# A change to a kernel

A Trainium2 kernel in Tile for eight cores. Each change is traced through the code before it is run; then its result is given, and at the end why.

## The inputs

From the reference program:

~~~python
D_MODEL = 1024
BATCH = 1
SEQ = 128
DEPTH = 2
DEC_BATCH = 1
DEC_SEQ = 512
PAST_LEN = 128
GRID_W = 64
POOL_WINDOWS = (2, 4, 8, 16)
POOL_GROUPS = 4
POOL_CH = D_MODEL // 16
POOL_WIDTH = POOL_GROUPS * POOL_CH
FNET_HEADS = 4
FNET_CH = D_MODEL // 16
FNET_WIDTH = FNET_HEADS * FNET_CH
ATTN_HEADS = 4
QK_DIM = D_MODEL // 16
V_DIM = 2 * QK_DIM
Q_WIDTH = ATTN_HEADS * 2 * QK_DIM
ATTN_WIDTH = ATTN_HEADS * V_DIM
IN_WIDTH = POOL_WIDTH + FNET_WIDTH + 2 * Q_WIDTH + ATTN_WIDTH
MIX_WIDTH = POOL_WIDTH + FNET_WIDTH + ATTN_WIDTH
IN_SPLITS = (POOL_WIDTH, POOL_WIDTH + FNET_WIDTH, POOL_WIDTH + FNET_WIDTH + Q_WIDTH, POOL_WIDTH + FNET_WIDTH + 2 * Q_WIDTH)
D_FF = 2816
N_MOD = 9
ROPE_BASE = 10000.0
ROPE_AXIS_DIM = QK_DIM // 2
Q_BLOCK = 128
ATTN_SCALE = QK_DIM ** -0.5
EPS = 1e-6
kernel_name = 'hybrid_pool_fourier_diffattn_prefix_step'
_drawn_inputs = setup_float32
def setup_float32(seed: int = 0) -> dict:
    key = jax.random.key(0)
    ks = jax.random.split(key, 25)
    def nrm(i, shape, s):
        return jax.random.normal(ks[i], shape, jnp.float32) * s
    return {
        'x_prompt': nrm(0, (BATCH, SEQ, D_MODEL), 1.0),
        'x_sample': nrm(1, (DEC_BATCH, DEC_SEQ, D_MODEL), 1.0),
        'cache_k': nrm(2, (DEC_BATCH, DEPTH, PAST_LEN, ATTN_HEADS, 2 * QK_DIM), 1.0),
        'cache_v': nrm(3, (DEC_BATCH, DEPTH, PAST_LEN, ATTN_HEADS, V_DIM), 1.0),
        'c': nrm(4, (DEC_BATCH, D_MODEL), 1.0),
        'c_ctx': nrm(5, (D_MODEL,), 1.0),
        'norm_g': 1.0 + nrm(6, (DEPTH, 3, D_MODEL), 0.1),
        'ada_w': nrm(7, (DEPTH, D_MODEL, N_MOD * D_MODEL), 0.5 * D_MODEL ** -0.5),
        'ada_b': nrm(8, (DEPTH, N_MOD * D_MODEL), 0.02),
        'ffn1_wi': nrm(9, (DEPTH, D_MODEL, 2 * D_FF), D_MODEL ** -0.5),
        'ffn1_wo': nrm(10, (DEPTH, D_FF, D_MODEL), D_FF ** -0.5),
        'ffn2_wi': nrm(11, (DEPTH, D_MODEL, 2 * D_FF), D_MODEL ** -0.5),
        'ffn2_wo': nrm(12, (DEPTH, D_FF, D_MODEL), D_FF ** -0.5),
        'w_in': nrm(13, (DEPTH, D_MODEL, IN_WIDTH), D_MODEL ** -0.5),
        'w_out': nrm(14, (DEPTH, MIX_WIDTH, D_MODEL), MIX_WIDTH ** -0.5),
        'q_norm_g': 1.0 + nrm(15, (DEPTH, QK_DIM), 0.1),
        'k_norm_g': 1.0 + nrm(16, (DEPTH, QK_DIM), 0.1),
        'lam_q1': nrm(17, (DEPTH, QK_DIM), 0.1),
        'lam_k1': nrm(18, (DEPTH, QK_DIM), 0.1),
        'lam_q2': nrm(19, (DEPTH, QK_DIM), 0.1),
        'lam_k2': nrm(20, (DEPTH, QK_DIM), 0.1),
        'attn_out_g': 1.0 + nrm(21, (DEPTH, V_DIM), 0.1),
        'pool_w': nrm(22, (DEPTH, POOL_GROUPS, POOL_CH, POOL_CH), POOL_CH ** -0.5),
        'pool_scale': 1.0 + nrm(23, (DEPTH, POOL_WIDTH), 0.1),
        'fnet_w': nrm(24, (DEPTH, FNET_HEADS, FNET_CH, FNET_CH), FNET_CH ** -0.5),
    }
def setup_float32(seed=0):
    import zlib
    import numpy as np
    out = dict(_drawn_inputs(seed))
    spreads = {}
    factors = {'q_norm_g': 5.733,
     'lam_q1': 8.0,
     'lam_k1': 7.757,
     'lam_q2': 2.868,
     'lam_k2': 8.0,
     'attn_out_g': 2.683,
     'pool_scale': 2.994}
    for name, (base, spread) in spreads.items():
        noise = np.random.default_rng([zlib.crc32(name.encode()), seed]).standard_normal(out[name].shape)
        drawn = base * np.exp(spread * noise) if base else spread * noise
        out[name] = jnp.asarray(drawn.astype(out[name].dtype))
    for name, factor in factors.items():
        out[name] = (out[name] * factor).astype(out[name].dtype)
    return out
def setup_inputs():
    return {k: jnp.asarray(v).astype(jnp.bfloat16) for k, v in setup_float32(0).items()}
~~~

## The kernel

This version passes the check below. Parts that the changes do not touch are left out, as marked.

~~~python
import math
import numpy as np
import ml_dtypes
import concourse.bass as bass
from concourse import mybir
from concourse.kernels.custom_comms.mesh import tile_mesh_allgather_device, tile_mesh_alltoall_device
BF = mybir.dt.bfloat16
F32 = mybir.dt.float32
ALU = mybir.AluOpType
ACTF = mybir.ActivationFunctionType
AX = mybir.AxisListType
GROUPS = [list(range(8))]
ALL = ("core_a", "core_b", "hbm")
D = 1024
FF = 2816
FC = FF // 8
EPS = 1e-6
SCALE = 64 ** -0.5
LAM_INIT = [0.8 - 0.6 * math.exp(-0.3 * l) for l in range(2)]
P_, S0, S1 = 0, 1, 2
STREAMS = [(512, 128, 1, 0), (0, 256, 2, 1), (256, 256, 2, 1)]
FT = [(0, 128), (128, 128), (256, 96)]
ADA = [(0, 16), (16, 48), (48, 72)]
def input_shard_spec():
    return {
        "x_prompt": (None, None, ALL),
        "x_sample": (None, None, ALL),
        "cache_k": (None, None, None, ("core_a", "core_b"), None),
        "cache_v": (None, None, None, ("core_a", "core_b"), None),
        "c": (None, ALL),
        "c_ctx": (ALL,),
# ... lines 32 to 37 left out
def _bf(a):
    return np.ascontiguousarray(np.asarray(a, dtype=np.float32).astype(ml_dtypes.bfloat16))
def _tables():
    inv = 1.0 / (10000.0 ** (np.arange(0, 32, 2, dtype=np.float64) / 32))
# ... lines 42 to 46 left out
    cos = np.tile(np.cos(ang), (2, 1))
    sin = np.tile(np.sin(ang), (2, 1))
# ... lines 49 to 54 left out
    def pool(L, w):
        i = np.arange(L)
        lo, hi = np.clip(i - w // 2, 0, L), np.clip(i + w // 2, 0, L)
        m = np.zeros((L, L))
        for a in range(L):
            m[a, lo[a]:hi[a]] = 1.0 / (hi[a] - lo[a])
        return m - np.eye(L)
    def dft(L):
        a = 2 * np.pi * (np.outer(np.arange(L), np.arange(L)) % L) / L
        return np.cos(a) / math.sqrt(L), np.sin(a) / math.sqrt(L)
    c64, s64 = dft(64)
    big = np.zeros((8, 128, 4, 1024))
    small = np.zeros((8, 128, 256))
    ac = np.zeros((8, 64, 128))
    for r in range(8):
        for L in (512, 128):
            if r < 4:
                m1, m2 = pool(L, (2, 4, 8, 16)[r]), np.zeros((L, L))
            else:
                m1, m2 = dft(L)
            both = np.concatenate([m1.T, m2.T], axis=1)
            if L == 512:
                big[r] = both.reshape(4, 128, 1024).transpose(1, 0, 2)
# ... lines 78 to 92 left out
    blk[64:, 1] = 1.0
    return dict(cos=_bf(cos), sin=_bf(sin), rotT=_bf(rot.T), big=_bf(big), small=_bf(small), ac=_bf(ac),
                mask=mask, sel=sel, blk=_bf(blk), ident=_bf(np.eye(128)))
def kernel(tc, ins, outs):
    nc = tc.nc
    V, S, P, T, SY = nc.vector, nc.scalar, nc.gpsimd, nc.tensor, nc.sync
    con = {k: nc.inline_tensor(v, name="tab_" + k) for k, v in _tables().items()}
    pid = nc.partition_id()
    ET = mybir.EngineType
    from contextlib import ExitStack
    with ExitStack() as es:
# ... lines 104 to 106 left out
        py = es.enter_context(tc.psum_pool(name="py", bufs=2))
        pm = es.enter_context(tc.psum_pool(name="pm", bufs=2))
        es.enter_context(tc.manual_schedule(engines={ET.PE, ET.Activation, ET.DVE, ET.SP, ET.Pool}))
        def wt(shape, name, dt=BF):
            return wp.tile(shape, dt, name=name)
        def at(shape, name, dt=BF, bufs=None):
            return ap.tile(shape, dt, name=name) if bufs is None else ap.tile(shape, dt, name=name, bufs=bufs)
        def zt():
            return pz.tile([128, 2, 512], F32, name="zt")
        def yt(shape=(128, 512), dt=F32):
            return py.tile(list(shape), dt, name="yt")
        def mt(shape=(128, 512), dt=F32):
            return pm.tile(list(shape), dt, name="mt")
        def bcast(dst, src, pattern, stream):
            tile_mesh_allgather_device(tc, dst, src, pattern, replica_groups=GROUPS, stream=stream)
        last = [None]
        def mm(*a, **k):
            last[0] = T.matmul(*a, **k)
        def spin(k, ps=None):
            ps = mt() if ps is None else ps
            for _ in range(k):
                T.matmul(ps[:], junk[:, 0:128], junk[:], start=True, stop=True)
        def small_load(out, in_):
            S.dma_start(out=out, in_=in_)
        def load(out, in_, gate=None):
            d = SY.dma_start(out=out, in_=in_)
            g = last[0] if gate is None else gate
            if g is not None and gate is not False:
                tc.add_manual_dep(d.ins, g.ins.name,
                                  mybir.DependencyInfo(mybir.DependencyClass.Sync, mybir.DependencyReason.DATA),
                                  reason="load order")
# ... lines 138 to 143 left out
        S.dma_start(out=cond_raw[:, 0:1], in_=ins["c_ctx"][:].rearrange("(p o) -> p o", o=1))
        S.dma_start(out=cond_raw[:, 1:2], in_=ins["c"][:, :].rearrange("o p -> p o"))
        adas = [[None] * 3 for _ in range(2)]
        def load_ada(l, g, gate=None):
            a, b = ADA[g]
            adas[l][g] = wp.tile([128, (b - a) * 128], BF, name=f"ada{g}")
            load(adas[l][g][:], ins["ada_w"][l, :, a * 128:b * 128], gate)
# ... lines 151 to 161 left out
        wi, wo = {}, {}
        def load_wi(l, which, j, gate=None):
            if j == 0:
                wi[l, which] = wt([128, 8, 2, FC], f"wi{which}")
            src = ins[f"ffn{which}_wi"]
            load(wi[l, which][:, :, j, :], src[l, :, bass.ds(pid * FC + j * FF, FC)].rearrange("(k p) f -> p k f", p=128),
                 gate)
        def load_wo(l, which, gate=None):
            o = wt([128, 3, D], f"wo{which}")
            so = ins[f"ffn{which}_wo"]
            load(o[:, 0:2, :], so[l, 0:256, :].rearrange("(k p) f -> p k f", p=128), gate)
            load(o[0:96, 2, :], so[l, 256:352, :], gate)
            wo[l, which] = o
# ... lines 175 to 184 left out
        ownm = [wt([128, 9, 2], f"ownm{l}", F32) for l in range(2)]
# ... lines 186 to 188 left out
        adrc = {}
        def ada_mm(l, g):
            a, b = ADA[g]
            n = (b - a) * 2
            ps = mt((128, n))
            for i in range(b - a):
                mm(ps[:, 2 * i:2 * i + 2], adas[l][g][:, i * 128:(i + 1) * 128], cond[:], start=True, stop=True)
            part = at([128, n], f"adpart{g}", F32, bufs=1)
            r = V.tensor_copy(part[:], ps[:])
            rc = at([128, 8, n], f"adrecv{g}", F32, bufs=1)
            bcast(rc[:], part[:], "R p f -> S p R f", "ada")
            adrc[l, g] = rc
            return r
        def ada_post(l, g):
            a, b = ADA[g]
            rc = adrc[l, g]
            mv = mods[l][:, a:b, :]
            r = V.tensor_reduce(mv.rearrange("p g c -> p (g c)"), rc[:].rearrange("p r f -> p f r"), axis=AX.X, op=ALU.add)
            V.tensor_tensor(mv, mv, adab[l][:, a:b].unsqueeze(2).to_broadcast([128, b - a, 2]), op=ALU.add)
            m0, m1 = a // 8, b // 8
            V.tensor_copy(ownm[l][:, m0:m1, :].unsqueeze(2),
                          mv.rearrange("p (m k) c -> p m k c", k=8)[:, :, bass.ds(pid, 1), :])
            for s in range(3):
                if m0 <= 3 * s + 1 < m1:
                    V.scalar_tensor_tensor(gmod[l][:, s, :], ownm[l][:, 3 * s + 1, :], 1.0,
                                           vec[:, 3 * l + s:3 * l + s + 1].to_broadcast([128, 2]), op0=ALU.add, op1=ALU.mult)
                if s != 1 and m0 <= 3 * s + 2 < m1:
                    V.tensor_scalar(ownm[l][:, 3 * s + 2, :], ownm[l][:, 3 * s + 2, :], 0.25, None, op0=ALU.mult)
            return r
        xT = wt([128, 640], "xT", F32)
        HO = [2, 0, 0]
        hT = [wt([128, 8, HO[i] + n + 2 * t], f"hT{i}") for i, (_, n, t, _c) in enumerate(STREAMS)]
        yrecv = [wt([128, 8, n], f"yrecv{i}") for i, (_, n, t, _c) in enumerate(STREAMS)]
        msgs, sqs = [None] * 3, [None] * 3
        def norm_sq(ci):
            c0, n, t, c = STREAMS[ci]
            msgs[ci] = at([128, n + 2 * t], f"msg{ci}", bufs=1)
            sqs[ci] = at([128, n], f"sq{ci}", bufs=1)
            S.activation(sqs[ci][:], xT[:, c0:c0 + n], ACTF.Square)
        def norm_msg(l, s, ci):
            c0, n, t, c = STREAMS[ci]
            return V.tensor_scalar(msgs[ci][:, 0:n], xT[:, c0:c0 + n], gmod[l][:, s, c:c + 1], None, op0=ALU.mult)
        def norm_ss(ci):
            c0, n, t, c = STREAMS[ci]
            ps = mt((128, t))
            for i in range(t):
                mm(ps[:, i:i + 1], sqs[ci][:, i * 128:(i + 1) * 128], ones[:], start=True, stop=True)
            hl = msgs[ci][:, n:n + 2 * t].rearrange("p (t j) -> p t j", j=2)
            V.tensor_copy(hl[:, :, 0], ps[:])
            V.tensor_tensor(hl[:, :, 1], ps[:], hl[:, :, 0], op=ALU.subtract)
        def norm_send(l, s, ci):
            if ci == P_:
                V.tensor_copy(hT[P_][:, :, 0:2], mods[l][:, 24 * s:24 * s + 8, :])
            bcast(hT[ci][:, :, HO[ci]:], msgs[ci][:], "R p f -> S p R f", f"h{ci}")
        def norm_a(l, s, ci):
            norm_sq(ci)
            norm_msg(l, s, ci)
        def norm_b(l, s, ci):
            norm_ss(ci)
            norm_send(l, s, ci)
        def newton(out, x, shape):
            I32 = mybir.dt.int32
            sh, a = at(shape, "nw_s", I32), at(shape, "nw_a", F32)
            V.tensor_scalar(sh[:], x[:].bitcast(I32), 1, None, op0=ALU.logical_shift_right)
            V.tensor_scalar(out[:].bitcast(I32), sh[:], -1, 0x5F3759DF, op0=ALU.mult, op1=ALU.add)
            for _ in range(2):
                V.scalar_tensor_tensor(a[:], out[:], -0.5, out[:], op0=ALU.mult, op1=ALU.mult)
                V.tensor_tensor(a[:], a[:], x[:], op=ALU.mult)
                V.scalar_tensor_tensor(out[:], a[:], 1.5, out[:], op0=ALU.add, op1=ALU.mult)
        def rstd_a(ci, dve=False, mix=False):
            _, n, t, _c = STREAMS[ci]
            ss = at([128, t], f"ss{ci}", F32)
            V.tensor_reduce(ss[:], hT[ci][:, :, HO[ci] + n:].rearrange("p r (t j) -> p t r j", j=2), axis=AX.XY,
                                op=ALU.add)
            V.tensor_scalar(ss[:], ss[:], 1.0 / D, EPS, op0=ALU.mult, op1=ALU.add)
            rb = at([128, t], f"rb{ci}")
            rs = at([128, t], f"rs{ci}", F32)
# ... lines 266 to 268 left out
            else:
                P.tensor_tensor(rb[:], ss[:], neghalf[:, 0:t], op=ALU.pow)
                if mix:
                    P.tensor_tensor(rs[:], ss[:], neghalf[:, 0:t], op=ALU.pow)
            return rs, rb
        def rstd_b(ci, rb, width):
            _, n, t, _c = STREAMS[ci]
            ps = mt((128, n))
            for i in range(t):
                mm(ps[:, i * 128:(i + 1) * 128], rb[:, i:i + 1].to_broadcast([128, 128]), ident[:], start=True, stop=True)
            rT = at([128, width], f"rT{ci}", bufs=1)
            S.activation(rT[:, 0:n], ps[:], ACTF.Copy)
            return rT
        cbs = {}
        def ffn(l, s, ci, first=False):
            c0, n, t, c = STREAMS[ci]
            which = 1 if s == 0 else 2
            w = wi[l, which]
            h = hT[ci]
            pr = ci == P_
            off = HO[ci]
            if pr:
                cbs[l, s] = wt([128, 3, 2, 2], f"cb{which}", F32)
            cb = cbs[l, s]
            _, rb = rstd_a(ci, first)
            rT = None
            gs, pend = [], []
            def wi_mm(z, j, f):
                f0, fm = FT[f]
                for k in range(8):
                    mm(z[0:fm, j, 0:off + n], w[:, k, j, f0:f0 + fm], h[:, k, 0:off + n], start=k == 0, stop=k == 7)
            def consume(f, z):
                f0, fm = FT[f]
                if pr:
                    V.tensor_copy(cb[0:fm, f, :, :], z[0:fm, :, 0:2])
                tt = at([128, 2, n], f"tt{ci}", bufs=3 if pr else 2)
                V.tensor_tensor(tt[0:fm], z[0:fm, :, off:off + n], rT[0:fm, 0:n].unsqueeze(1).to_broadcast([fm, 2, n]),
                                op=ALU.mult)
                g = at([128, n], f"g{ci}_{f}", bufs=1)
                nb = 3 if pr else 2
                x0, th = at([128, n], f"x0{ci}", F32, bufs=nb), at([128, n], f"th{ci}", F32, bufs=nb)
                S.activation(x0[0:fm], tt[0:fm, 0, :], ACTF.Identity, bias=cb[0:fm, f, 0, c:c + 1])
                S.activation(th[0:fm], x0[0:fm], ACTF.Tanh, scale=0.5)
                def gate():
                    V.scalar_tensor_tensor(x0[0:fm], th[0:fm], 1.0, x0[0:fm], op0=ALU.add, op1=ALU.mult)
                    V.scalar_tensor_tensor(g[0:fm], tt[0:fm, 1, :], cb[0:fm, f, 1, c:c + 1], x0[0:fm], op0=ALU.add,
                                           op1=ALU.mult)
                gs.append(g)
                pend.append(gate)
            if pr:
                for f in range(3):
                    z = yt()[:, 0:260].rearrange("p (j f) -> p j f", j=2)
                    for j in range(2):
                        wi_mm(z, j, f)
                    if f == 1:
                        rT = rstd_b(ci, rb, n)
                        consume(0, prev)
                        consume(1, z)
                        pend[0]()
# ... lines 328 to 348 left out
            snd = ap.tile([128, 8, n], BF, name=f"snd{ci}", tag=f"snd{ci}", bufs=1)
# ... lines 350 to 354 left out
            def yb(b, f):
                f0, fm = FT[f]
                for i in range(nd):
                    d = b * nd + i
                    mm(banks[b][:, i * n:(i + 1) * n], wo[l, which][0:fm, f, d * 128:(d + 1) * 128], gs[f][0:fm, :],
                       start=f == 0 and i == 0, stop=f == 2 and i == nd - 1)
            for b in range(len(banks)):
                yb(b, 0)
            if pr:
                yield
            for b in range(len(banks)):
                yb(b, 1)
            yield
            sv = [snd[:, b * nd:(b + 1) * nd, :].rearrange("p d f -> p (d f)") for b in range(len(banks))]
            if not pr:
                yb(2, 2)
                yb(3, 2)
                S.activation(snd[:, 4:8, :].rearrange("p d f -> p (d f)"), zy[:].rearrange("p a b -> p (a b)"), ACTF.Copy)
            yb(0, 2)
            S.activation(sv[0], banks[0], ACTF.Copy)
            yb(1, 2)
            V.tensor_copy(sv[1], banks[1])
            tile_mesh_alltoall_device(tc, yrecv[ci][:], snd[:], "R p S f -> S p R f", replica_groups=GROUPS, stream=f"h{ci}")
            yield
        fin = [wt([128, n], f"fin{i}") for i, (_, n, t, _c) in enumerate(STREAMS)]
        def residual(l, s, ci, y):
            c0, n, t, c = STREAMS[ci]
            dst = fin[ci][:] if l == 1 and s == 2 else xT[:, c0:c0 + n]
            V.scalar_tensor_tensor(dst, y, ownm[l][:, 3 * s + 2, c:c + 1], xT[:, c0:c0 + n], op0=ALU.mult, op1=ALU.add)
        def recv(l, s, ci):
            c0, n, t, c = STREAMS[ci]
            r = yrecv[ci]
            i = V.tensor_tensor(r[:, 0:4, :], r[:, 0:4, :], r[:, 4:8, :], op=ALU.add)
            V.tensor_tensor(r[:, 0:2, :], r[:, 0:2, :], r[:, 2:4, :], op=ALU.add)
            u1 = at([128, n], f"u1_{ci}", F32, bufs=1)
            V.tensor_tensor(u1[:], r[:, 0, :], r[:, 1, :], op=ALU.add)
            residual(l, s, ci, u1[:])
            return i
        def final(ci):
            c0, n, t, c = STREAMS[ci]
            tm = at([128, t, 128], f"tm{ci}", bufs=1)
            ps = mt((128, t, 128), BF)
            for i in range(t):
                T.transpose(ps[:, i, :], fin[ci][:, i * 128:(i + 1) * 128], ident[:])
            V.tensor_copy(tm[:], ps[:])
            full = ap.tile([128, t, 8, 128], BF, name=f"full{ci}", tag=f"snd{ci}", bufs=1)
            bcast(full[:], tm[:], "R p t f -> S p t R f", f"h{ci}")
            fv = full[:].rearrange("p t r f -> p t (r f)")
            if ci == P_:
                SY.dma_start(out=outs[0][0, :, :], in_=fv[:, 0, :])
            else:
                SY.dma_start(out=outs[1][0, c0:c0 + n, :].rearrange("(t p) f -> p t f", p=128), in_=fv)
        wqk, wvu, wuo, woo, kraw, vraw, polw, fnew, pscl = {}, {}, {}, {}, {}, {}, {}, {}, {}
        def load_win(l):
            a = wt([128, 8, 2, 128], "wqk_")
            b = wt([128, 8, 192], "wvu_")
            win = ins["w_in"]
            def cols(first, n, scale, sh=0):
                base = ((pid >> 1) & 3) * scale + first if sh else pid * scale + first
                return win[l, :, bass.ds(base, n)].rearrange("(k p) f -> p k f", p=128)
            load(a[:, :, 1, :], cols(1024, 128, 128, 1))
            load(a[:, :, 0, :], cols(512, 128, 128, 1))
            load(b[:, :, 0:128], cols(1536, 128, 128, 1))
            load(b[:, :, 128:192], cols(0, 64, 64))
            wqk[l], wvu[l] = a, b
        def load_small(l):
            kraw[l] = wt([128, 128], "kraw_")
            vraw[l] = wt([128, 128], "vraw_")
            small_load(kraw[l][:], ins["cache_k"][0, l, :, 0, :])
            small_load(vraw[l][:], ins["cache_v"][0, l, :, 0, :])
            polw[l] = wt([64, 64], "polw_")
            fnew[l] = wt([64, 64], "fnew_")
            pscl[l] = wt([64, 1], "pscl_")
            small_load(polw[l][:], ins["pool_w"][l, bass.ds(pid & 3, 1), :, :].rearrange("o c d -> (o c) d"))
            small_load(fnew[l][:], ins["fnet_w"][l, bass.ds(pid & 3, 1), :, :].rearrange("o c d -> (o c) d"))
            small_load(pscl[l][:], ins["pool_scale"][l, bass.ds((pid & 3) * 64, 64)].rearrange("(p o) -> p o", o=1))
        def load_wout(l):
            u = wt([64, 8, 128], "wuo_")
            o = wt([128, 4, 128], "woo_")
            load(u[:], ins["w_out"][l, 0:512, :].rearrange("(k p) f -> p k f", p=64))
            load(o[:], ins["w_out"][l, 512:1024, :].rearrange("(k p) f -> p k f", p=128))
            wuo[l], woo[l] = u, o
        cosT, sinT = wt([128, 512], "cosT"), wt([128, 512], "sinT")
        rotT, blk = wt([128, 128], "rotT"), wt([128, 2], "blk")
        big, small = wt([128, 4, 1024], "big"), wt([128, 256], "small")
        ac = wt([64, 128], "ac")
        mask, sel = wt([64, 2], "mask", F32), wt([128, 2], "sel", F32)
        lamv = wt([128, 4, 2, 64], "lamv")
        def own(name):
            c = con[name]
            if len(c.shape) == 3:
                return c[bass.ds(pid, 1), :, :].rearrange("o p f -> (o p) f")
            return c[bass.ds(pid, 1), :, :, :].rearrange("o p t f -> (o p) t f")
        def load_tabs():
            small_load(rotT[:], con["rotT"][:, :])
            small_load(blk[:], con["blk"][:, :])
            small_load(ac[:], own("ac"))
            small_load(mask[:], own("mask"))
            small_load(sel[:], own("sel"))
            small_load(small[:], own("small"))
        def load_lam():
            for j, nm in enumerate(("lam_q1", "lam_k1", "lam_q2", "lam_k2")):
                small_load(lamv[:, j, :, :], ins[nm][:, :].partition_broadcast(128))
        lp = wt([128, 2, 2, 64], "lp", F32)
        lame = wt([128, 2, 2], "lame", F32)
        neglam = wt([128, 2], "neglam", F32)
        def prep_lam_a():
            for j in range(2):
                V.tensor_tensor(lp[:, j, :, :], lamv[:, 2 * j, :, :], lamv[:, 2 * j + 1, :, :], op=ALU.mult)
            V.tensor_reduce(lame[:], lp[:], axis=AX.X, op=ALU.add)
        def prep_lam_b():
            S.activation(lame[:], lame[:], ACTF.Exp)
            for l in range(2):
                V.scalar_tensor_tensor(neglam[:, l:l + 1], lame[:, 1, l:l + 1], -LAM_INIT[l], lame[:, 0, l:l + 1],
                                       op0=ALU.add, op1=ALU.subtract)
        coskq = wt([128, 2, 384], "coskq")
        sinkq = wt([128, 2, 384], "sinkq")
        half = pid & 1
        def prep_sin():
            for ci in range(2):
                S.activation(sinkq[:, ci, 0:256], sinT[:, ci * 256:ci * 256 + 256], ACTF.Copy)
                S.activation(sinkq[:, ci, 256:384], sinT[:, bass.ds(half * 128 + ci * 256, 128)], ACTF.Copy)
        mixc = {}
        def prep_mix(l):
            kT = wt([128, 640], "kT_")
            vv = wt([128, 5, 192], "vv_")
# ... lines 481 to 485 left out
            wsel = wt([64, 64], "wsel_")
            V.tensor_scalar(wsel[:], polw[l][:], mask[:, 0:1], None, op0=ALU.mult)
            V.scalar_tensor_tensor(wsel[:], fnew[l][:], mask[:, 1:2], wsel[:], op0=ALU.mult, op1=ALU.add)
            sc = wt([64, 1], "sc_", F32)
            V.scalar_tensor_tensor(sc[:], pscl[l][:], mask[:, 0:1], mask[:, 1:2], op0=ALU.mult, op1=ALU.add)
            sbf = wt([128, 8, 2], "sbf_")
            V.tensor_copy(sbf[:], mods[l][:, 24:32, :])
            rk, rq = wt([128, 128], "rk_"), wt([128, 128], "rq_")
            S.activation(rk[:], rotT[:], ACTF.Copy, scale=kg)
            S.activation(rq[:], rotT[:], ACTF.Copy, scale=qg[:])
            S.activation(vv[:, 0, 0:128], vraw[l][:], ACTF.Copy)
            mixc[l] = dict(kT=kT, vv=vv, qg=qg, kg=kg, rk=rk, rq=rq, og=og, sc=sc, wsel=wsel, sbf=sbf)
        def prep_mix_pe(l):
            mc = mixc[l]
            tp = mt((128, 128), BF)
            T.transpose(tp[:], kraw[l][:], ident[:])
            S.activation(mc["kT"][:, 0:128], tp[:], ACTF.Copy)
            ps = mt((128, 64))
            mm(ps[:], ac[:], mc["wsel"][:], start=True, stop=True)
            mc["ast"] = wt([128, 64], "ast_")
            S.activation(mc["ast"][:], ps[:], ACTF.Copy)
        def prep_cos(l):
            mc = mixc[l]
            for ci in range(2):
                S.activation(coskq[:, ci, 0:256], cosT[:, ci * 256:ci * 256 + 256], ACTF.Copy, scale=mc["kg"])
                S.activation(coskq[:, ci, 256:384], cosT[:, bass.ds(half * 128 + ci * 256, 128)], ACTF.Copy,
                             scale=mc["qg"][:])
        def prep_cvu(l):
            cvu = wt([128, 2, 192], "cvu_", F32)
            ps = mt((128, 2, 192))
            for c in range(2):
                for k in range(8):
                    mm(ps[:, c, :], mixc[l]["sbf"][:, k, c:c + 1].to_broadcast([128, 128]), wvu[l][:, k, :], start=k == 0,
                       stop=k == 7)
            S.activation(cvu[:], ps[:], ACTF.Copy)
            mixc[l]["cvu"] = cvu
        qTs = {}
        def mix_in(l, ci):
# ... lines 524 to 536 left out
            if not pr:
                hq = ap.tile([128, 8, 128], BF, name="hq", tag=f"snd{ci}", bufs=1)
# ... lines 539 to 609 left out
        def umix(l, pr):
            mc = mixc[l]
            n = 128 if pr else 512
            ps = yt()
            for j in range(2):
                if pr:
                    mm(ps[j * 64:j * 64 + 64, 0:128], mc["vP"][:, 128:192], small[:, j * 128:(j + 1) * 128], start=True,
                       stop=True)
                else:
                    for i in range(4):
                        mm(ps[j * 64:j * 64 + 64, :], mc["vv"][:, 1 + i, 128:192], big[:, i, j * 512:(j + 1) * 512],
                           start=i == 0, stop=i == 3)
            st = at([128, n], f"ust{n}", bufs=1)
            S.activation(st[:], ps[:, 0:n], ACTF.Copy)
            yield
            ps = yt()
            mm(ps[0:64, 0:n], mc["ast"][:], st[:], start=True, stop=True)
            um = at([64, n], f"um{n}", bufs=1)
            S.activation(um[:], ps[0:64, 0:n], ACTF.Copy, scale=mc["sc"][:])
            bcast(urecv[:, :, 512:640] if pr else urecv[:, :, 0:512], um[:], "R p f -> S p R f", "mu")
            yield
# ... lines 631 to 685 left out
        def newcache(l):
            mc = mixc[l]
            tp = mt((128, 128), BF)
            T.transpose(tp[:], mc["kP"][:], ident[:])
            kv = at([128, 128], "kv", bufs=1)
            V.tensor_scalar(kv[:], tp[:], sel[:, 0:1], None, op0=ALU.mult)
            V.scalar_tensor_tensor(kv[:], mc["vP"][:, 0:128], sel[:, 1:2], kv[:], op0=ALU.mult, op1=ALU.add)
            kr = wt([128, 8, 128], f"kvrecv{l}")
            bcast(kr[:], kv[:], "R p f -> S p R f", "kv")
            return kr
        def store_cache(l, kr):
            v = kr[:].rearrange("p (h s) f -> p h s f", s=2)
            SY.dma_start(out=outs[2][0, l, :, :, :], in_=v[:, :, 0, :])
            SY.dma_start(out=outs[3][0, l, :, :, :], in_=v[:, :, 1, :])
        def mix_out(l, ci):
            c0, n, t, c = STREAMS[ci]
            y = yt()
            for r in range(8):
                mm(y[:, 0:n], wuo[l][:, r, :], urecv[:, r, c0:c0 + n], start=r == 0, stop=False)
            yield
            q0 = {P_: 256, S0: 0, S1: 128}[ci]
            for h in range(4):
                mm(y[:, 0:n].rearrange("p (s j) -> p s j", s=2), woo[l][:, h, :], orecv[:, 2 * h:2 * h + 2, q0:q0 + n // 2],
                   start=False, stop=h == 3)
            residual(l, 1, ci, y[:, 0:n])
            yield
        def drive(gen, hooks):
            for i, _ in enumerate(gen):
                for f in hooks.get(i, ()):
                    f()
        def nx(g):
            return lambda: next(g, None)
        def L(f, *a):
            return lambda: f(*a)
        def run(g):
            for _ in g:
                pass
        def xpose(t):
            tp = mt((128, 128), BF)
            T.transpose(tp[:], xs_raw[:, t, :] if t < 4 else xp_raw[:], ident[:])
            V.tensor_copy(xT[:, t * 128:(t + 1) * 128], tp[:])
        xpose(4)
        tp = mt((128, 6), BF)
# ... lines 729 to 732 left out
        V.tensor_copy(adab[0][:], tp[:])
        norm_sq(P_)
        g0 = ada_mm(0, 0)
        load_wi(0, 1, 0, g0)
        norm_ss(P_)
        for t in range(4):
            xpose(t)
        norm_sq(S0)
        norm_sq(S1)
        ada_post(0, 0)
        g1 = norm_msg(0, 0, P_)
        norm_send(0, 0, P_)
        load_wi(0, 1, 1, g1)
        norm_msg(0, 0, S0)
        norm_ss(S0)
        norm_send(0, 0, S0)
        norm_msg(0, 0, S1)
        norm_ss(S1)
        norm_send(0, 0, S1)
        def load_vecs():
            for j, nm in enumerate(("q_norm_g", "k_norm_g")):
                for hlf in range(2):
                    small_load(vec_raw[6 + 2 * j:8 + 2 * j, hlf * 64:hlf * 64 + 64], ins[nm][:, :])
            small_load(vec_raw[10:12, :], ins["attn_out_g"][:, :])
            small_load(adab_raw[1][:], ins["ada_b"][1, :].rearrange("(g p) -> g p", p=128))
        def prep_vec():
            tp = mt((128, 12), BF)
            T.transpose(tp[:], vec_raw[:], ident[0:12, 0:12])
            V.tensor_copy(vec[:, 6:12], tp[:, 6:12])
            tp = mt((128, 72), BF)
            T.transpose(tp[:], adab_raw[1][:], ident[0:72, 0:72])
            V.tensor_copy(adab[1][:], tp[:])
        def load_rope():
            load(cosT[:], con["cos"][:, :])
            load(sinT[:], con["sin"][:, :])
        def load_big():
            load(big[:], own("big"))
        spin(4)
        f0 = ffn(0, 0, P_, True)
        next(f0)
        load_wo(0, 1)
        next(f0)
        load_ada(0, 1)
        next(f0)
        load_vecs()
        load_tabs()
        run(f0)
        drive(ffn(0, 0, S0), {
            0: [L(ada_mm, 0, 1), L(load_win, 0), L(load_small, 0)],
            2: [L(ada_post, 0, 1)],
            3: [L(recv, 0, 0, P_), L(norm_a, 0, 1, P_), load_rope],
            5: [L(norm_b, 0, 1, P_), prep_vec, L(load_ada, 0, 2)],
            6: [L(prep_mix, 0)],
            7: [],
        })
        mps = [None, None]
        for l in range(2):
            mp = mix_in(l, P_) if l == 0 else mps[1]
            up = umix(l, True)
            m0, m1 = mix_in(l, S0), mix_in(l, S1)
            ap_, a0, a1 = attend(l, 256, 64, True), attend(l, 0, 128, False), attend(l, 128, 128, False)
            us = umix(l, False)
            xP, x0, x1 = (mix_out(l, ci) for ci in range(3))
            fp = ffn(l, 2, P_)
            if l == 0:
                drive(ffn(0, 0, S1), {
                    0: [nx(mp), L(prep_mix_pe, 0), load_big],
                    1: [L(recv, 0, 0, S0), L(norm_a, 0, 1, S0), L(prep_cvu, 0), load_lam],
                    2: [nx(mp), L(load_wi, 0, 2, 0), prep_sin],
                    3: [L(ada_mm, 0, 2)],
                    4: [L(norm_b, 0, 1, S0), nx(mp), L(load_wi, 0, 2, 1)],
                    5: [nx(mp), nx(up), L(ada_post, 0, 2)],
                    6: [prep_lam_a, L(load_wout, 0), L(load_ada, 1, 0)],
                    7: [nx(m0), nx(up), prep_lam_b],
                })
            else:
                drive(ffn(1, 0, S1), {
                    0: [nx(ap_), nx(ap_)],
                    1: [L(recv, 1, 0, S0), L(norm_a, 1, 1, S0)],
                    2: [nx(ap_)],
                    3: [nx(ap_)],
                    4: [L(norm_b, 1, 1, S0), nx(ap_)],
                    5: [nx(ap_)],
                    6: [nx(ap_)],
                    7: [nx(m0)],
                })
            if l == 1:
                run(xP)
                norm_a(1, 2, P_)
            next(m0)
            if l == 1:
                norm_b(1, 2, P_)
            else:
                next(ap_)
                next(ap_)
            r = recv(l, 0, S1)
            norm_a(l, 1, S1)
            if l == 0:
                load_wo(0, 2, r)
                prep_cos(0)
            next(m0)
            norm_b(l, 1, S1)
            next(m0)
            if l == 1:
                next(fp)
                next(fp)
            else:
                next(ap_)
            next(m0)
            if l == 0:
                next(ap_)
            next(m0)
            if l == 1:
                next(fp)
            else:
                next(ap_)
                next(ap_)
                next(ap_)
            next(m1)
            next(m1)
            next(m1)
            next(m1)
            if l == 0:
                run(xP)
                norm_a(0, 2, P_)
            next(us)
            next(m1)
            next(us)
            next(m1)
            if l == 0:
                norm_b(0, 2, P_)
            next(a0)
            next(a0)
            next(a1)
            next(a1)
            if l == 0:
                next(fp)
                next(fp)
                next(fp)
            next(a0)
            next(a1)
            run(fp)
            next(a0)
            next(a0)
            next(a1)
            next(a1)
            next(x0)
            next(a0)
            next(a0)
            next(a1)
            next(a1)
            next(x0)
            norm_a(l, 2, S0)
            next(x1)
            norm_b(l, 2, S0)
            next(x1)
            norm_a(l, 2, S1)
            spin(2)
            norm_b(l, 2, S1)
            kr = [None]
            def cache(l=l, kr=kr):
                kr[0] = newcache(l)
            def put_cache(l=l, kr=kr):
                store_cache(l, kr[0])
            if l == 0:
                load_wi(1, 1, 0)
                drive(ffn(0, 2, S0), {
                    0: [L(ada_mm, 1, 0)],
                    1: [L(recv, 0, 2, P_), L(load_wi, 1, 1, 1)],
                    2: [L(ada_post, 1, 0), L(norm_a, 1, 0, P_), L(load_wo, 1, 1), L(load_ada, 1, 1)],
                    3: [L(norm_b, 1, 0, P_)],
                    4: [cache, L(load_win, 1), L(load_small, 1)],
                    6: [put_cache],
                    7: [L(load_ada, 1, 2)],
                })
                drive(ffn(1, 0, P_), {0: [L(ada_mm, 1, 1), L(load_wout, 1)]})
                drive(ffn(0, 2, S1), {
                    0: [L(ada_post, 1, 1)],
                    1: [L(recv, 0, 2, S0), L(norm_a, 1, 0, S0)],
                    3: [L(recv, 1, 0, P_), L(norm_a, 1, 1, P_)],
                    4: [L(norm_b, 1, 0, S0), L(prep_mix, 1)],
                    5: [L(norm_b, 1, 1, P_), L(prep_mix_pe, 1)],
                    6: [L(ada_mm, 1, 2), L(prep_cos, 1)],
                    7: [L(prep_cvu, 1)],
                })
                load_wi(1, 2, 0)
                mp = mps[1] = mix_in(1, P_)
                up = umix(1, True)
                drive(ffn(1, 0, S0), {
                    0: [nx(mp)],
                    1: [L(recv, 0, 2, S1), L(norm_a, 1, 0, S1), L(load_wi, 1, 2, 1)],
                    2: [nx(mp)],
                    3: [nx(mp), L(load_wo, 1, 2)],
                    4: [L(norm_b, 1, 0, S1), nx(mp), nx(up)],
                    5: [nx(up)],
                    6: [L(ada_post, 1, 2)],
                })
            else:
                drive(ffn(1, 2, S0), {
                    0: [cache],
                    1: [L(recv, 1, 2, P_)],
                    3: [L(final, P_)],
                    5: [put_cache],
                })
                drive(ffn(1, 2, S1), {
                    1: [L(recv, 1, 2, S0)],
                    3: [L(final, S0)],
                })
                recv(1, 2, S1)
                final(S1)
~~~

## The check

Each version is built for the chip and then run in the instruction-level simulator with its race detector on. The run must end, and the outputs must be finite and agree with the reference within bounds. A version can fail by a data race, a semaphore race, a deadlock, NaN or inf, wrong values, a read of memory that it has not written, or a refusal by the build. The simulator fills memory that was never written with NaN and refuses most reads of bytes that still belong to an earlier tile. Tile gives a tile its slot at its first write; tiles of one tag take their slots in the order in which the code first writes them, while other ready work may be reordered; a deadlock over slots is found when the kernel is built.

## Change 1, to the kernel above

~~~diff
--- before.py
+++ after.py
@@ -3,7 +3,7 @@
 import ml_dtypes
 import concourse.bass as bass
 from concourse import mybir
-from concourse.kernels.custom_comms.mesh import tile_mesh_allgather_device, tile_mesh_alltoall_device
+from concourse.kernels.custom_comms.mesh import tile_mesh_allgather_device, tile_mesh_alltoall_device, tile_mesh_einops_device
 BF = mybir.dt.bfloat16
 F32 = mybir.dt.float32
 ALU = mybir.AluOpType
@@ -306,7 +306,7 @@
                                 op=ALU.mult)
                 g = at([128, n], f"g{ci}_{f}", bufs=1)
                 nb = 3 if pr else 2
-                x0, th = at([128, n], f"x0{ci}", F32, bufs=nb), at([128, n], f"th{ci}", F32, bufs=nb)
+                x0, th = at([128, n], f"x0{ci}", bufs=nb), at([128, n], f"th{ci}", F32, bufs=nb)
                 S.activation(x0[0:fm], tt[0:fm, 0, :], ACTF.Identity, bias=cb[0:fm, f, 0, c:c + 1])
                 S.activation(th[0:fm], x0[0:fm], ACTF.Tanh, scale=0.5)
                 def gate():
@@ -374,16 +374,25 @@
             S.activation(sv[0], banks[0], ACTF.Copy)
             yb(1, 2)
             V.tensor_copy(sv[1], banks[1])
-            tile_mesh_alltoall_device(tc, yrecv[ci][:], snd[:], "R p S f -> S p R f", replica_groups=GROUPS, stream=f"h{ci}")
+            if summed(l, s, ci):
+                tile_mesh_einops_device(tc, yrecv[ci][:, 0, :], snd[:], reduce="R p S f -> S p f", op=ALU.add,
+                                        replica_groups=GROUPS, stream=f"h{ci}")
+            else:
+                tile_mesh_alltoall_device(tc, yrecv[ci][:], snd[:], "R p S f -> S p R f", replica_groups=GROUPS,
+                                          stream=f"h{ci}")
             yield
         fin = [wt([128, n], f"fin{i}") for i, (_, n, t, _c) in enumerate(STREAMS)]
         def residual(l, s, ci, y):
             c0, n, t, c = STREAMS[ci]
             dst = fin[ci][:] if l == 1 and s == 2 else xT[:, c0:c0 + n]
-            V.scalar_tensor_tensor(dst, y, ownm[l][:, 3 * s + 2, c:c + 1], xT[:, c0:c0 + n], op0=ALU.mult, op1=ALU.add)
+            return V.scalar_tensor_tensor(dst, y, ownm[l][:, 3 * s + 2, c:c + 1], xT[:, c0:c0 + n], op0=ALU.mult, op1=ALU.add)
+        def summed(l, s, ci):
+            return ci == P_ or (l, s) == (0, 2) or (ci == S0 and s == 2)
         def recv(l, s, ci):
             c0, n, t, c = STREAMS[ci]
             r = yrecv[ci]
+            if summed(l, s, ci):
+                return residual(l, s, ci, r[:, 0, :])
             i = V.tensor_tensor(r[:, 0:4, :], r[:, 0:4, :], r[:, 4:8, :], op=ALU.add)
             V.tensor_tensor(r[:, 0:2, :], r[:, 0:2, :], r[:, 2:4, :], op=ALU.add)
             u1 = at([128, n], f"u1_{ci}", F32, bufs=1)
@@ -418,16 +427,17 @@
             load(b[:, :, 128:192], cols(0, 64, 64))
             wqk[l], wvu[l] = a, b
         def load_small(l):
+            ld = small_load if l == 0 else load
             kraw[l] = wt([128, 128], "kraw_")
             vraw[l] = wt([128, 128], "vraw_")
-            small_load(kraw[l][:], ins["cache_k"][0, l, :, 0, :])
-            small_load(vraw[l][:], ins["cache_v"][0, l, :, 0, :])
+            ld(kraw[l][:], ins["cache_k"][0, l, :, 0, :])
+            ld(vraw[l][:], ins["cache_v"][0, l, :, 0, :])
             polw[l] = wt([64, 64], "polw_")
             fnew[l] = wt([64, 64], "fnew_")
             pscl[l] = wt([64, 1], "pscl_")
-            small_load(polw[l][:], ins["pool_w"][l, bass.ds(pid & 3, 1), :, :].rearrange("o c d -> (o c) d"))
-            small_load(fnew[l][:], ins["fnet_w"][l, bass.ds(pid & 3, 1), :, :].rearrange("o c d -> (o c) d"))
-            small_load(pscl[l][:], ins["pool_scale"][l, bass.ds((pid & 3) * 64, 64)].rearrange("(p o) -> p o", o=1))
+            ld(polw[l][:], ins["pool_w"][l, bass.ds(pid & 3, 1), :, :].rearrange("o c d -> (o c) d"))
+            ld(fnew[l][:], ins["fnet_w"][l, bass.ds(pid & 3, 1), :, :].rearrange("o c d -> (o c) d"))
+            ld(pscl[l][:], ins["pool_scale"][l, bass.ds((pid & 3) * 64, 64)].rearrange("(p o) -> p o", o=1))
         def load_wout(l):
             u = wt([64, 8, 128], "wuo_")
             o = wt([128, 4, 128], "woo_")
@@ -779,12 +789,14 @@
         run(f0)
         drive(ffn(0, 0, S0), {
             0: [L(ada_mm, 0, 1), L(load_win, 0), L(load_small, 0)],
-            2: [L(ada_post, 0, 1)],
-            3: [L(recv, 0, 0, P_), L(norm_a, 0, 1, P_), load_rope],
-            5: [L(norm_b, 0, 1, P_), prep_vec, L(load_ada, 0, 2)],
-            6: [L(prep_mix, 0)],
-            7: [],
+            3: [L(ada_post, 0, 1), L(recv, 0, 0, P_), L(norm_sq, P_), L(norm_msg, 0, 1, P_), load_rope],
+            4: [L(load_ada, 0, 2)],
+            5: [L(norm_b, 0, 1, P_)],
+            7: [prep_vec],
         })
+        def seq(g, k):
+            for _ in range(k):
+                next(g)
         mps = [None, None]
         for l in range(2):
             mp = mix_in(l, P_) if l == 0 else mps[1]
@@ -796,35 +808,31 @@
             fp = ffn(l, 2, P_)
             if l == 0:
                 drive(ffn(0, 0, S1), {
-                    0: [nx(mp), L(prep_mix_pe, 0), load_big],
-                    1: [L(recv, 0, 0, S0), L(norm_a, 0, 1, S0), L(prep_cvu, 0), load_lam],
-                    2: [nx(mp), L(load_wi, 0, 2, 0), prep_sin],
-                    3: [L(ada_mm, 0, 2)],
-                    4: [L(norm_b, 0, 1, S0), nx(mp), L(load_wi, 0, 2, 1)],
-                    5: [nx(mp), nx(up), L(ada_post, 0, 2)],
-                    6: [prep_lam_a, L(load_wout, 0), L(load_ada, 1, 0)],
-                    7: [nx(m0), nx(up), prep_lam_b],
+                    0: [L(prep_mix, 0), load_big],
+                    1: [L(recv, 0, 0, S0), L(norm_a, 0, 1, S0), load_lam, nx(mp)],
+                    2: [L(load_wi, 0, 2, 0), prep_sin],
+                    3: [L(prep_mix_pe, 0), nx(mp)],
+                    4: [L(norm_b, 0, 1, S0), L(load_wi, 0, 2, 1), L(prep_cvu, 0)],
+                    5: [nx(mp)],
+                    6: [L(load_wout, 0), L(load_ada, 1, 0), L(ada_mm, 0, 2)],
+                    7: [nx(m0), prep_lam_a, prep_lam_b],
                 })
             else:
                 drive(ffn(1, 0, S1), {
-                    0: [nx(ap_), nx(ap_)],
+                    0: [nx(mp)],
                     1: [L(recv, 1, 0, S0), L(norm_a, 1, 1, S0)],
-                    2: [nx(ap_)],
-                    3: [nx(ap_)],
-                    4: [L(norm_b, 1, 1, S0), nx(ap_)],
-                    5: [nx(ap_)],
-                    6: [nx(ap_)],
+                    2: [nx(mp)],
+                    3: [nx(mp), L(ada_post, 1, 2)],
+                    4: [L(norm_b, 1, 1, S0), nx(up)],
+                    5: [nx(ap_), nx(ap_), nx(up)],
                     7: [nx(m0)],
                 })
-            if l == 1:
-                run(xP)
-                norm_a(1, 2, P_)
+            if l == 0:
+                next(mp)
             next(m0)
-            if l == 1:
-                norm_b(1, 2, P_)
-            else:
-                next(ap_)
-                next(ap_)
+            if l == 0:
+                next(up)
+            seq(ap_, 2)
             r = recv(l, 0, S1)
             norm_a(l, 1, S1)
             if l == 0:
@@ -833,42 +841,25 @@
             next(m0)
             norm_b(l, 1, S1)
             next(m0)
-            if l == 1:
-                next(fp)
-                next(fp)
-            else:
-                next(ap_)
-            next(m0)
             if l == 0:
-                next(ap_)
-            next(m0)
-            if l == 1:
-                next(fp)
-            else:
-                next(ap_)
-                next(ap_)
-                next(ap_)
-            next(m1)
-            next(m1)
-            next(m1)
-            next(m1)
-            if l == 0:
-                run(xP)
-                norm_a(0, 2, P_)
+                next(up)
+                ada_post(0, 2)
+            seq(ap_, 2)
+            seq(m0, 2)
+            run(ap_)
+            seq(m1, 2)
+            run(xP)
+            norm_a(l, 2, P_)
+            seq(m1, 2)
             next(us)
+            norm_b(l, 2, P_)
             next(m1)
             next(us)
             next(m1)
-            if l == 0:
-                norm_b(0, 2, P_)
-            next(a0)
-            next(a0)
-            next(a1)
-            next(a1)
-            if l == 0:
-                next(fp)
-                next(fp)
-                next(fp)
+            seq(fp, 2)
+            seq(a0, 2)
+            seq(a1, 2)
+            next(fp)
             next(a0)
             next(a1)
             run(fp)
@@ -898,34 +889,35 @@
                 load_wi(1, 1, 0)
                 drive(ffn(0, 2, S0), {
                     0: [L(ada_mm, 1, 0)],
-                    1: [L(recv, 0, 2, P_), L(load_wi, 1, 1, 1)],
-                    2: [L(ada_post, 1, 0), L(norm_a, 1, 0, P_), L(load_wo, 1, 1), L(load_ada, 1, 1)],
-                    3: [L(norm_b, 1, 0, P_)],
-                    4: [cache, L(load_win, 1), L(load_small, 1)],
-                    6: [put_cache],
+                    1: [L(recv, 0, 2, P_), L(load_wi, 1, 1, 1), L(norm_sq, P_), L(ada_post, 1, 0)],
+                    2: [L(load_wo, 1, 1), L(load_ada, 1, 1)],
+                    3: [L(norm_msg, 1, 0, P_)],
+                    4: [L(norm_b, 1, 0, P_)],
+                    5: [L(load_win, 1), L(load_small, 1)],
                     7: [L(load_ada, 1, 2)],
                 })
-                drive(ffn(1, 0, P_), {0: [L(ada_mm, 1, 1), L(load_wout, 1)]})
+                drive(ffn(1, 0, P_), {0: [L(load_wout, 1)], 4: [cache]})
                 drive(ffn(0, 2, S1), {
-                    0: [L(ada_post, 1, 1)],
-                    1: [L(recv, 0, 2, S0), L(norm_a, 1, 0, S0)],
-                    3: [L(recv, 1, 0, P_), L(norm_a, 1, 1, P_)],
-                    4: [L(norm_b, 1, 0, S0), L(prep_mix, 1)],
-                    5: [L(norm_b, 1, 1, P_), L(prep_mix_pe, 1)],
-                    6: [L(ada_mm, 1, 2), L(prep_cos, 1)],
-                    7: [L(prep_cvu, 1)],
+                    0: [L(ada_mm, 1, 1)],
+                    1: [],
+                    2: [],
+                    3: [L(recv, 0, 2, S0), L(norm_a, 1, 0, S0)],
+                    5: [L(ada_post, 1, 1), L(recv, 1, 0, P_), L(norm_sq, P_)],
+                    6: [L(norm_b, 1, 0, S0), put_cache],
+                    7: [L(norm_msg, 1, 1, P_)],
                 })
                 load_wi(1, 2, 0)
                 mp = mps[1] = mix_in(1, P_)
                 up = umix(1, True)
                 drive(ffn(1, 0, S0), {
-                    0: [nx(mp)],
-                    1: [L(recv, 0, 2, S1), L(norm_a, 1, 0, S1), L(load_wi, 1, 2, 1)],
-                    2: [nx(mp)],
-                    3: [nx(mp), L(load_wo, 1, 2)],
-                    4: [L(norm_b, 1, 0, S1), nx(mp), nx(up)],
-                    5: [nx(up)],
-                    6: [L(ada_post, 1, 2)],
+                    0: [L(norm_b, 1, 1, P_)],
+                    1: [L(prep_mix, 1)],
+                    2: [L(ada_mm, 1, 2)],
+                    3: [L(recv, 0, 2, S1), L(norm_a, 1, 0, S1), L(load_wi, 1, 2, 1)],
+                    4: [L(prep_mix_pe, 1)],
+                    5: [L(prep_cvu, 1), nx(mp)],
+                    6: [L(norm_b, 1, 0, S1), L(load_wo, 1, 2), L(prep_cos, 1)],
+                    7: [],
                 })
             else:
                 drive(ffn(1, 2, S0), {
~~~

### Trace

1. Hunks in order.
 - The import adds `tile_mesh_einops_device`.
 - In `consume`, `x0{ci}` goes from F32 to bf16 with the same `bufs`.
 - The end of `ffn` picks einops-reduce into `yrecv[ci][:, 0, :]` or the old all-to-all. `residual` returns its instruction, and `summed` and a short `recv` are added.
 - `load_small` uses `load` (SP queue, gated) for l=1.
 - First S0 drive: `ada_post(0,1)`, `prep_vec`, `prep_mix` and `load_ada(0,2)` move. `seq` is added.
 - The `ffn(l,0,S1)` drives and the middle section reorder `mp`, `up`, `ap_`, `xP`, `fp`.
 - The l=0 tail reorders the ada, norm, cache and prep hooks.

2. bf16 `x0`. `S.activation(x0[0:fm], tt..., Identity, bias=cb...)` writes bf16 in SBUF, and Tanh reads it. `scalar_tensor_tensor(x0, th, 1.0, x0)` then writes back in place with identical patterns, and the second gate op reads it. ScalarE and VectorE compute in fp32 inside, so the cost is two bf16 roundings before a `g` that is itself bf16. `x0` shrinks from 1024 to 512 bytes per partition for n=256. No race arises, and the rounding is of the size `tt` already carries.

3. Does every sender's choice match its receiver's? `summed` is true for all P_, for (0,2) on any stream, and for S0 with s=2. P_ has sends (0,0), (0,2), (1,0), (1,2), all reduced. S0 has (0,0) full, (0,2) reduced, (1,0) full, (1,2) reduced. S1 has (0,0) full, (0,2) reduced, (1,0) full, (1,2) full. `recv` calls the same function with the same arguments, so it never adds rows 1..7 left from an older exchange. `summed` is defined before any generator body runs.

4. Is the reduced value the same quantity? `"R p S f -> S p f"` sums over source R and leaves f=n, so the `[128, n]` slot `yrecv[:, 0, :]` fits. `residual` reads that slot as `y` in bf16 with the same gate column. The old route had two bf16 add levels and one F32 add, so a bf16 sum of eight is close. The helper's internals, scratch and accumulation dtype are not printed. Nothing printed shows a refusal.

5. `load_wo(0, 2, r)` takes `r = recv(0,0,S1)`. That call is unreduced, so `r` is still the first add. The other `recv` results are discarded.

6. Ada order, layer 0. `ada_mm(0,1)` is at hook 0 and `ada_post(0,1)` at hook 3, listed before `recv(0,0,P_)`. That recv reads `ownm[0][:, 2]`; ADA[1]=(16,48) gives modules 2..5, so it is written. `norm_msg(0,1,P_)` needs `gmod` s=1, from module 4 of the same call. `load_ada(0,2)` is at hook 4 of S0 and `ada_mm(0,2)` at hook 6 of S1. `ada_post(0,2)` comes before `norm_a(l,2,P_)`, which needs module 7. Closed in that order.

7. Ada order, layer 1. `prep_vec` writes `adab[1]` at hook 7 of the first S0 drive, long before `ada_post(1,0)`. `ada_mm(1,0)` is at hook 0 and `ada_post(1,0)` at hook 1, then `norm_msg(1,0,P_)` at 3 and `norm_b` at 4. `load_ada(1,1)` at hook 2 precedes `ada_mm(1,1)` in the next S1 drive, and `ada_post(1,1)` at 5 precedes `recv(1,0,P_)`. `load_ada(1,2)` reuses `ada2` after `ada_mm(0,2)`. `ada_mm(1,2)` is at hook 2 of `ffn(1,0,S0)`; its post, at hook 3 of the S1 drive, precedes `norm_a(1,2,P_)`.

8. Split norms. `norm_sq(P_)` allocates `msg0` and `sq0` (bufs=1) and `norm_msg` fills the message later. Between `norm_sq` at hook 5 and `norm_msg(1,1,P_)` at 7, then `norm_b(1,1,P_)` at hook 0 of the next drive, no other P_ norm runs and `xT[:, 512:640]` is not rewritten. The broadcast into `hT[P_]` at that point follows `ffn(1,0,P_)`, fully driven, so its readers are already issued. `norm_b(1,2,P_)` follows four `mp` steps.

9. Generator counts. The passing code calls `next(m0)` five times after one `nx`, and `next(m1)` six times. The new code makes six of each as well. `next(ap_)` was called seven times at l=0; the new l=1 path makes 2+2+2=6 before `run(ap_)`. `umix` prints two yields and two calls are made in each layer. `next(mp)` is now a bare fourth call at l=0, where the old four calls were tolerant `nx`. Whether a prompt `mix_in` has a fourth yield is in left-out lines.

10. `cache` moves to hook 4 of `ffn(1,0,P_)`. Does that generator reach i=4? The printed yields for P_ are three: after `yb(b,0)`, after `yb(b,1)`, and at the end. `next(f0)` before `load_wo(0,1)` needs at least one hidden yield before `wo` is read, so indices 0..3 are certain. Index 4 needs one more in left-out lines. If absent, `store_cache` would subscript None. This stays open, as the lines are left out. When it runs, `mixc[0]["kP"]` and `vP` are still layer 0's, because `mix_in(1, P_)` is stepped later.

11. `prep_mix(0)` at S1 hook 0 precedes the first `nx(mp)` at hook 1, so `mixc[0]` exists. `vec[:, 6:12]` is written by `prep_vec` earlier. `prep_cvu(0)` is at hook 4, while the second `nx(mp)` is at hook 3; formerly it followed `prep_cvu`. Whether that step reads `mc["cvu"]` is in left-out lines. The third step at hook 5 follows it. At l=1 `prep_cvu(1)` precedes all steps.

12. Producer order for the mix. At l=0 `next(up)` follows the fourth `mp` step, as before. `run(ap_)` and the second `up` step come before `run(xP)`, so `urecv[..., 512:640]` and the prompt part of `orecv` have been sent. `xP` takes a `yt` and releases it within `run`.

13. PSUM with `fp` paused. Formerly at l=1 `fp` stood at two yields over `m0` steps, and at three yields over `us`, which takes `yt`, and over `a0`, `a1`. Now it stands at two over the first two steps of `a0` and `a1`. In the printed loop both first `z` tiles are consumed at f==1. The exact holding is in left-out lines of `ffn` and `attend`; no cycle is visible.

14. `load_small(1)` on SP waits for an earlier matmul, and `kraw_`, `polw_` and `pscl_` had their layer 0 reads in `prep_mix(0)` and `prep_mix_pe(0)`. The tile dependencies make `prep_mix(1)` wait for the transfer. The Trainium skill's DMA page says completion is known only by the semaphore's full count, which these tracked tiles supply. `put_cache` on the same queue follows `cache` in the code.

15. Weight slots. `load_win(1)` at hook 5 follows `m1`. `load_wo(1,2)` at hook 6 follows `ffn(0,2,S1)` and precedes `ffn(1,2,P_)`. `load_wi(1,1,0)` follows `ffn(0,0,S1)`. All producers precede their consumers.

16. Weighing. No printed line shows a fault. The riskiest new access is the read of `yrecv[:, 0, :]` in `recv`, closed by `if summed(l, s, ci):` standing identically on both sides. The remaining risks are unseen: the yield counts of steps 9 and 10, the `cvu` read of step 11, and the einops helper. The forecast is that it passes.

Verdict before the run: it passes the check (chance of passing: 77 in 100).

### Result

The version passed the check.

## Why change 1 passed

A near version read memory that it had not written, or went out of bounds:

~~~text
concourse.bass_interp.WorkerFailure: Worker process crashed during simulation: 2 (exit code 1), 3 (exit code 1), 4 (exit code 1), 5 (exit code 1), 6 (exit code 1), 7 (exit code 1), 8 (exit code 1)
Worker 2 raised RuntimeError: Attempt to read data for sbuf tensor ownm0_150 (id: 22) accessed memory that's uninitialized
(The other workers' errors are in this exception's `raised`, and on stderr.)
~~~

From that version to this one:

~~~diff
--- before.py
+++ after.py
@@ -790,5 +790,5 @@
         drive(ffn(0, 0, S0), {
             0: [L(ada_mm, 0, 1), L(load_win, 0), L(load_small, 0)],
-            3: [L(recv, 0, 0, P_), L(norm_sq, P_), L(ada_post, 0, 1), L(norm_msg, 0, 1, P_), load_rope],
+            3: [L(ada_post, 0, 1), L(recv, 0, 0, P_), L(norm_sq, P_), L(norm_msg, 0, 1, P_), load_rope],
             4: [L(load_ada, 0, 2)],
             5: [L(norm_b, 0, 1, P_)],
@@ -823,5 +823,5 @@
                     1: [L(recv, 1, 0, S0), L(norm_a, 1, 1, S0)],
                     2: [nx(mp)],
-                    3: [nx(mp)],
+                    3: [nx(mp), L(ada_post, 1, 2)],
                     4: [L(norm_b, 1, 1, S0), nx(up)],
                     5: [nx(ap_), nx(ap_), nx(up)],
@@ -903,5 +903,5 @@
                     2: [],
                     3: [L(recv, 0, 2, S0), L(norm_a, 1, 0, S0)],
-                    5: [L(recv, 1, 0, P_), L(norm_sq, P_), L(ada_post, 1, 1)],
+                    5: [L(ada_post, 1, 1), L(recv, 1, 0, P_), L(norm_sq, P_)],
                     6: [L(norm_b, 1, 0, S0), put_cache],
                     7: [L(norm_msg, 1, 1, P_)],
~~~

The change could most easily have broken in the order of `ada_post` against `recv`, because it moves `ada_post(0, 1)` into the same hook as `recv(0, 0, P_)`, and `recv` ends, as before, in `residual`, which multiplies by `ownm[l][:, 3 * s + 2, c:c + 1]`. For (0,0) that is module 2. `ADA` gives group 0 the 128-column blocks 0 to 15, so `ownm` modules 0 and 1; module 2 is first written by `ada_post(0, 1)`, which covers 2 to 5. The line that keeps it right is `3: [L(ada_post, 0, 1), L(recv, 0, 0, P_), ...]`: the write stands before the read.

The near version put `L(ada_post, 0, 1)` after `L(recv, 0, 0, P_)` in that hook. Its run stopped on a read of uninitialized `ownm0_150`, layer 0's `ownm`, which matches this read. Its `5: [L(recv, 1, 0, P_), L(norm_sq, P_), L(ada_post, 1, 1)]` has the same inversion on `ownm[1]`; the run stopped on layer 0, so that failure is not run. The third move adds `ada_post(1, 2)`, without which modules 6 to 8 of `ownm[1]` have no printed writer; also not run alone.

The rule comes from the code and the message: Tile orders a read after the writes the code has already issued, and cannot supply one that comes later. The matching `summed` calls on send and receive keep `recv` from reading the other exchange's layout; the waits inside the reduce helper are not printed.

On a chip. No chip run of this version is shown, and a pass in the simulator leaves that open.

The trace in hindsight. The forecast was right. Step 6 decided it, naming `ownm[0][:, 2]`, modules 2..5 and the hook order; step 7 did the same for layer 1. The counts of step 9 hold: `m0` gets six calls (1+1+1+1+2), as does `m1`. Step 13 leaves out that `fp` now also stands at its third yield over the third step of `a0` and `a1`. Step 16 ranked the `yrecv` read as riskiest, though the near version broke at `ownm`. Steps 9, 10, 11 and 13 rested on left-out lines; the pass settles for the simulator that `cache` at hook 4 runs, that the fourth `next(mp)` finds a yield, and that no slot cycle or unwritten `cvu` read arises.

To carry over. When hooks are reordered, list for each receive step which modulation group its gate column belongs to, and check that the `ada_post` writing that group stands earlier in the code that is run, in the same hook list or before it.
